# A change to a kernel

A Trainium2 kernel in raw Bass. Each change is traced through the code before it is run; then its result is given, and at the end why.

## The inputs

From the reference program:

~~~python
D_MODEL = 1024
BATCH = 1
SEQ = 256
DEPTH = 2
HEAD_DIM = 64
EPS = 1e-6
A_HEADS = 8
A_PATTERNS = ((128, 1), (512, 4), (2048, 16))
B_Q_HEADS = 8
B_KV_HEADS = 2
B_GROUP = B_Q_HEADS // B_KV_HEADS
B_WINDOW = 128
ATTN_BLOCK = 128
ROPE_THETA = 500000.0
ROT_DIM = HEAD_DIM // 4
C_HEADS = 8
C_KEY_DIM = D_MODEL // C_HEADS
C_VAL_DIM = D_MODEL // C_HEADS
C_CHUNK = 64
D_FF = (7 * D_MODEL) // 2
N_EXPERTS = 8
TOP_K = 2
MOE_BLOCK = 128
N_EVEN = (DEPTH + 1) // 2
N_ODD = DEPTH // 2
A_WIDTH = A_HEADS * HEAD_DIM
B_Q_WIDTH = B_Q_HEADS * HEAD_DIM
B_KV_WIDTH = B_KV_HEADS * HEAD_DIM
IN_ATTN = 3 * A_WIDTH + B_Q_WIDTH + 2 * B_KV_WIDTH
MIX_ATTN = A_WIDTH + B_Q_WIDTH
C_K_WIDTH = C_HEADS * C_KEY_DIM
C_V_WIDTH = C_HEADS * C_VAL_DIM
IN_REC = 2 * C_K_WIDTH + 2 * C_V_WIDTH
kernel_name = "hybrid_dilated_swa_hgrn2_moe"
~~~

The reference program's inputs, by name, type and shape:

~~~text
x: float32 [1, 256, 1024]
positions: int32 [1, 256]
g_mix: float32 [2, 1024]
g_ffn: float32 [2, 1024]
g_final: float32 [1024]
w_in_attn: float32 [1, 1024, 2304]
w_out_attn: float32 [1, 1024, 1024]
attn_sinks: float32 [1, 8]
w_in_rec: float32 [1, 1024, 4096]
rec_lower_bounds: float32 [2, 1024]
rec_norm_g: float32 [1, 1024]
w_out_rec: float32 [1, 1024, 1024]
w_gate_dense: float32 [1, 1024, 3584]
w_up_dense: float32 [1, 1024, 3584]
w_down_dense: float32 [1, 3584, 1024]
w_router: float32 [1, 1024, 8]
w_gate_moe: float32 [1, 8, 1024, 3584]
w_up_moe: float32 [1, 8, 1024, 3584]
w_down_moe: float32 [1, 8, 3584, 1024]
~~~

## The kernel

This version passes the check below. Parts that the changes do not touch are left out, as marked.

~~~python
from contextlib import ExitStack
import numpy as np
import concourse.bass as bass
from concourse import mybir
ALU = mybir.AluOpType
ACT = mybir.ActivationFunctionType
AX = mybir.AxisListType
F32 = mybir.dt.float32
F32R = mybir.dt.float32r
I32 = mybir.dt.int32
U32 = mybir.dt.uint32
U8 = mybir.dt.uint8
P = 128
TT = 2
TOK = P * TT
D = 1024
KC = D // P
EPS = 1e-6
HD = 64
AH, BH, KVH = 8, 8, 2
WIN_A, WIN_B = 128, 127
ROT = 16
THETA = 500000.0
CH = 8
FF = 3584
NE = 8
CAP = 128
UNIT = 2048
BLK = 512
RAW = 7
SPL = 3
FB = FF // BLK
FCH = FF // P
FFN_UNITS = 4 * FB + FCH // 2
LEAD = RAW + SPL
AHEAD = 3
LEVELS = 7
BIG = 3.0e38
SCALE = HD ** -0.5
GATE, UP, TR, YB = 0, 2, 4, 6
TB = (4, 5, 2, 3)
OWN = (2, 3, 4, 7)
OB = (5, 6, 4, 7)
SB, PB, VB = (0, 1), 2, (4, 5)
QKT = (0, 1, 2, 3, 6, 7, 3)
OUT_A = ((3, 6), (7, 0))
FILLER = {0: (6, 0, 0, 4), 1: (6, 1, 0, 4), 2: (7, 0, 0, 4), 3: (7, 1, 0, 4), 4: (8, 0, 0, 4), 5: (8, 1, 0, 4),
          8: (9, 0, 0, 2), 9: (9, 1, 0, 2), 11: (9, 0, 2, 4), 12: (9, 1, 2, 4),
          13: (10, 0, 0, 2), 14: (10, 0, 2, 4), 16: (10, 1, 0, 2), 17: (10, 1, 2, 4)}
SPLIT_AT = {2: 10, 4: 11, 8: 12, 16: 13}
LAST = ((TR, TR + 1), (GATE, UP))
OUT_R = ((0, 1), (6, 7))
class Tally:
    def __init__(self):
        self.count, self.per, self.var = {}, {}, None
    def at(self, key, less=0):
        c = self.count.get(key, 0) - less
        p = self.per.get(key, 0)
        return c if self.var is None or not p else self.var * p + c
    def step(self, key, by=1):
        self.count[key] = self.count.get(key, 0) + by
        return self.at(key)
    def enter(self, var, per):
        self.var, self.per, self.start = var, per, dict(self.count)
    def leave(self, rounds):
        for k in set(self.count) | set(self.per):
            got = self.count.get(k, 0) - self.start.get(k, 0)
            assert got == self.per.get(k, 0), (k, got, self.per.get(k, 0))
        self.count, self.var = dict(self.start), rounds
def spread(ap, dim, n):
    shape = list(ap.shape)
    assert shape[dim] == 1
    shape[dim] = n
    return ap.broadcast_to(shape)
def col_blocks(w, c0, n):
    v = w.rearrange("(k p) f -> p k f", p=P)
    return [v[:, h * 4:h * 4 + 4, c0:c0 + n] for h in range(2)]
def build(nc, x, positions, g_mix, g_ffn, g_final, w_in_attn, w_out_attn, attn_sinks, w_in_rec,
# ... lines 79 to 81 left out
    with ctx:
        def sb(name, shape, dt=F32):
            return ctx.enter_context(nc.sbuf_tensor(name, shape, dt))
        def sem(name):
            return ctx.enter_context(nc.semaphore(name))
# ... lines 87 to 89 left out
        X = sb("X", [P, TT, D])
        U = sb("U", [P, TT, D])
# ... lines 92 to 115 left out
        ST = sb("ST", [P, TOK], F32R)
# ... lines 117 to 130 left out
        bank = [ctx.enter_context(nc.psum_tensor(f"bank{i}", [P, BLK], F32)) for i in range(8)]
        def w_at(a, n):
            return work[:, a:a + n]
        NH = 2 * AH + BH + 2 * KVH + AH
# ... lines 135 to 149 left out
        V = w_at(11264, 2048).rearrange("p (t n) -> p t n", t=TT)
# ... lines 151 to 153 left out
        H = w_at(0, TT * FF).rearrange("p (t f) -> p t f", t=TT)
# ... lines 155 to 158 left out
        S = w_at(8704, TOK).rearrange("p (t c) -> p t c", t=TT)
        SL = w_at(8960, TOK).rearrange("p (t c) -> p t c", t=TT)
# ... lines 161 to 163 left out
        sent = nc.dram_tensor("sent", [(2 * NE + 1) * CAP, D], F32).ap()
        done = nc.dram_tensor("done", [2 * NE * CAP, D], F32).ap()
        outb = w_at(0, TT * D).rearrange("p (t n) -> p t n", t=TT)
        def outputs_at(t_part, h_part, j):
            return t_part[:, j, :] if j >= AH // 2 else h_part[:, j // 2, j % 2 * TOK:(j % 2 + 1) * TOK]
        def proj_place(nb, t, src):
            first = (0, AH, 28, 2 * AH, 2 * AH + BH)[nb]
            if nb == 3:
                return (proj[:, t, first:first + 8, :].rearrange("p (j a) d -> p a j d", a=2),
                        src[:].rearrange("p (a j d) -> p a j d", a=2, j=4))
            h = 4 if nb == 4 else 8
            return proj[:, t, first:first + h, :], src[:, 0:h * HD].rearrange("p (h d) -> p h d", h=h)
# ... lines 176 to 242 left out
        FILLS = {GATE: 4, GATE + 1: 3 + 1, UP: 4, UP + 1: 3 + 1, TR: 4, TR + 1: 3, YB: 1, YB + 1: 1}
        FULLS = {GATE + 1: 1, UP + 1: 1, TR: 4, TR + 1: 3}
        ROUND = dict([(f"fill{b}", c) for b, c in FILLS.items()] + [(f"full{b}", c) for b, c in FULLS.items()],
                     unit=FFN_UNITS)
        def level_bank(i, hf):
            return 4 + (1 + 2 * i + hf) % 4
        Y_FREED = (13, 14)
        ZEROED = 2 * NE - 1 + NE + 1
# ... lines 251 to 277 left out
            def expert_unit(u, e):
                if u >= 4 * FB:
                    return dv[:, bass.ds(e, 1), u - 4 * FB]
                b, h = u // 4, u % 2
                return (gv, uv)[u % 4 // 2][:, bass.ds(e, 1), 4 * h:4 * h + 4, b * BLK:(b + 1) * BLK]
# ... lines 283 to 302 left out
        def _(pool):
# ... lines 304 to 359 left out
            def link(ins):
                ins.then_inc(pool_seq, 1)
                seq[0] += 1
                pool.wait_ge(pool_seq, seq[0])
# ... lines 364 to 407 left out
            with pool.Fori(0, before) as i:
                pool.wait_ge(unit_done, i * FFN_UNITS + (U0 + 4 * FB + 1 - FFN_UNITS))
                pool.dma_start(xrow, sent_v[:, bass.ds(i + 1, 1), :]).then_inc(row_block, 16)
                pool.wait_ge(free[YB], i + Y_FREED[0] + 1)
                pool.wait_ge(free[YB + 1], i + Y_FREED[1] + 1)
                pool.dma_start(done_v[:, bass.ds(i, 1), :], ybuf).then_inc(y_stored, 16)
            pool.wait_ge(y_stored, before * 16 + 16)
# ... lines 415 to 422 left out
        def _(act):
            n = Tally()
            def link(ins):
                ins.then_inc(act_seq, 1)
                act.wait_ge(act_seq, n.step("seq"))
            def wait_full(b):
                n.step(f"fill{b}")
                act.wait_ge(full[b], n.step(f"full{b}"))
            def wait_units(k, *banks):
                saw_product(*banks)
                act.wait_ge(unit_done, unit_at(k))
            def unit_at(k):
                return k if n.var is None else n.var * FFN_UNITS + k
            def saw_product(*banks):
                for b in banks:
                    n.step(f"fill{b}")
            def drained(*banks):
                for b in banks:
                    act.wait_ge(free[b], n.at(f"fill{b}"))
            def saw(*banks):
                for b in banks:
                    n.step(f"fill{b}")
                    n.step(f"full{b}")
            def split_to(k):
                while n.count.get("u", 0) < k:
# ... lines 448 to 455 left out
                    for half, signal in ((slice(0, UNIT // 2), hi_half), (slice(UNIT // 2, UNIT), hi_done)):
                        if u == 1:
                            act.wait_ge(head_in if signal is hi_half else loaded[0], 16)
                        act.activation(w_hi[:, (u - 1) % SPL, half], raw[:, r, half], ACT.Copy).then_inc(signal, 1)
            act.dma_start(rows[0:16, :], g_mix.rearrange("l (k p) -> (l k) p", p=P)).then_inc(gain_in, 16)
# ... lines 461 to 468 left out
            def rms(k):
                for t in range(TT):
                    link(act.activation(U[:, t, :], X[:, t, :], ACT.Square, accum_out=ss[:, k, t:t + 1]))
                act.activation(ss[:, k, 2:4], ss[:, k, 0:2], ACT.Sqrt, scale=1.0 / D,
                               bias=epsc[:, 0:1]).then_inc(sq_done, 1)
            def t_hi_part(gain, first=None, parts=range(4)):
                for j in parts:
                    if j == 2 and first is not None:
                        split_to(first + 1)
                    wait_full(TB[j])
                    for c in range(2):
                        k = 2 * j + c
                        act.activation(t_hi[:, k, :], bank[TB[j]][:, c * TOK:(c + 1) * TOK], ACT.Copy,
                                       scale=col[:, gain + k:gain + k + 1]).then_inc(th_done, 1)
# ... lines 483 to 498 left out
            def place(nb, b):
                to, src = proj_place(nb, 0, bank[b])
                act.activation(to, src, ACT.Copy, scale=ss[:, 0, 4:5]).then_inc(free[b], 1)
            def qk_copy(j):
                c = min(2, 13 - 2 * j)
                act.activation(qkT[:, 2 * j:2 * j + c, :],
                               bank[QKT[j]][:, 0:c * TOK].rearrange("p (c n) -> p c n", c=c),
                               ACT.Copy).then_inc(free[QKT[j]], 1)
# ... lines 507 to 563 left out
            def out_proj(base, banks):
                split_to(base + 4)
                saw_product(*banks[0], *banks[1])
            def next_stage(k, gain, base, x_banks):
                split_to(base + 2)
                t_hi_part(gain, parts=(0, 1))
                if k < 3:
                    split_to(base + SPL)
                t_hi_part(gain, parts=(2, 3))
                drained(*x_banks)
                rms(k)
                act.wait_ge(rs_done, k + 1)
# ... lines 576 to 593 left out
            def hidden_hi(g):
                wait_full(TR + g % 2)
                act.activation(h_hi[:, g % 2, :], bank[TR + g % 2][:], ACT.Copy).then_inc(hh_done, 1)
            ffn_dense(13)
            next_stage(2, 8, 55, (YB, YB + 1, GATE, GATE + 1))
# ... lines 599 to 615 left out
            def evict(nb):
                saw_product(2 * nb % 4, 2 * nb % 4 + 1)
                act.wait_ge(unit_done, 63 + 2 * nb + 2)
                cs = slice(nb % 2 * BLK, (nb % 2 + 1) * BLK)
                for t in range(TT):
                    act.activation((V if nb < 2 else U)[:, t, cs], bank[2 * nb % 4 + t][:],
                                   ACT.Copy if nb < 2 else ACT.Silu,
                                   scale=ss[:, 2, 4 + t:5 + t]).then_inc(free[2 * nb % 4 + t], 1)
            def squares(t):
                for f4 in (2 * t, 2 * t + 1):
                    wait_full(OB[f4])
                    act.activation(sq[:, f4, :], bank[OB[f4]][:], ACT.Square).then_inc(osq_done, 1)
# ... lines 628 to 653 left out
            def gather_hi():
                for m, b in enumerate((GATE + 1, UP + 1)):
                    wait_full(b)
                    for c in range(4):
                        k = 4 * m + c
                        act.activation(t_hi[:, k, 0:CAP], bank[b][:, c * P:(c + 1) * P], ACT.Copy,
                                       scale=col[:, 24 + k:25 + k]).then_inc(th_done, 1)
# ... lines 661 to 664 left out
            def expert(last):
                act.activation(epsc[:, 2:3], epsc[:, 0:1], ACT.Silu)
                for b in range(FB):
                    split_to(U0 + 4 * b + 5)
                    wait_units(U0 + 4 * b + 2, GATE + b % 2)
                    act.activation(H[:, 0, b * BLK:(b + 1) * BLK], bank[GATE + b % 2][:],
                                   ACT.Silu).then_inc(free[GATE + b % 2], 1)
                    saw_product(UP + b % 2)
                    if last and b == 3:
                        wait_full(TR)
                        act.activation(ST[:], bank[TR][:, 0:TOK], ACT.Copy).then_inc(free[TR], 1)
                for g in range(2):
                    hidden_hi(g)
                split_to(U0 + 28 + SPL)
                if not last:
                    gather_hi()
                for g in range(2, 7):
                    split_to(U0 + 28 + 2 * (g - 2) + 2 + SPL)
                    hidden_hi(g)
                split_to(U0 + FFN_UNITS + (0 if last else AHEAD))
            with act.Fori(0, before) as i:
                n.enter(i, dict(ROUND, **{f"loaded{r}": 16 * FFN_UNITS // RAW for r in range(RAW)}, stored=16))
                expert(False)
                act.wait_ge(y_stored, n.step("stored", 16))
                wait_units(U0 + FFN_UNITS, YB, YB + 1)
                act.activation(ybuf[:, 0:BLK], bank[YB][:], ACT.Copy).then_inc(free[YB], 1)
                n.count["u"] = U0 + AHEAD
                n.leave(before)
            expert(True)
            act.activation(epsc[:, 2:3], epsc[:, 0:1], ACT.Sqrt)
            act.wait_ge(y_half, 1)
            act.activation(y_hi[0], bank[YB][:].rearrange("p (c n) -> p c n", c=4), ACT.Copy).then_inc(yh_done, 1)
            act.wait_ge(unit_done, unit_at(U0 + FFN_UNITS))
            act.activation(y_hi[1], bank[YB + 1][:].rearrange("p (c n) -> p c n", c=4), ACT.Copy).then_inc(yh_done, 1)
            saw_product(YB, YB + 1)
            def part_square(t, m):
                saw(LAST[t][m])
                drained(LAST[t][m])
                ms = slice(m * BLK, (m + 1) * BLK)
                act.activation(U[:, t, ms], X[:, t, ms], ACT.Square,
                               accum_out=ss[:, 4, 2 * m + t:2 * m + t + 1]).then_inc(part_sq, 1)
# ... lines 706 to 714 left out
        def _(dve):
            n = Tally()
            def link(ins):
                ins.then_inc(dve_seq, 1)
                dve.wait_ge(dve_seq, n.step("seq"))
            def wait_full(b):
                n.step(f"fill{b}")
                dve.wait_ge(full[b], n.step(f"full{b}"))
            def wait_units(k, *banks):
                saw_product(*banks)
                dve.wait_ge(unit_done, unit_at(k))
            def unit_at(k):
                return k if n.var is None else n.var * FFN_UNITS + k
            def saw_product(*banks):
                for b in banks:
                    n.step(f"fill{b}")
            def drained(*banks):
                for b in banks:
                    dve.wait_ge(free[b], n.at(f"fill{b}"))
            def saw(*banks):
                for b in banks:
                    n.step(f"fill{b}")
                    n.step(f"full{b}")
            def split_to(k):
                while n.count.get("u", 0) < k:
                    u = n.count["u"] = n.count.get("u", 0) + 1
                    n.step("unit")
                    s, r = (u - 1) % SPL, (u - 1) % RAW
                    for half, ready, signal in ((slice(0, UNIT // 2), hi_half, lo_half),
                                                (slice(UNIT // 2, UNIT), hi_done, lo_done)):
                        dve.wait_ge(ready, n.at("unit"))
                        dve.tensor_tensor(w_lo[:, s, half], raw[:, r, half], w_hi[:, s, half].bitcast(F32),
                                          ALU.subtract).then_inc(signal, 1)
            def inverse_rms(k):
                dve.wait_ge(sq_done, k + 1)
                dve.reciprocal(ss[:, k, 4:6], ss[:, k, 2:4]).then_inc(rs_done, 1)
                dve.wait_ge(rs_done, k + 1)
# ... lines 752 to 835 left out
            def place(nb, b):
                to, src = proj_place(nb, 1, bank[b])
                dve.tensor_scalar(to, src, ss[:, 0, 5:6], None, ALU.mult).then_inc(free[b], 1)
            def rotate(h0, h1, steps):
                x1, x2 = proj[:, :, h0:h1, 0:8], proj[:, :, h0:h1, 8:16]
                sin = spread(rope[:, 5].rearrange("p t (o d) -> p t o d", o=1), 2, h1 - h0)
                cos = spread(rope[:, 6].rearrange("p t (o d) -> p t o d", o=1), 2, h1 - h0)
                r = [rp[:, i, :, h0:h1, :] for i in range(4)]
                dve.tensor_tensor(r[0], x1, cos, ALU.mult).then_inc(rope_m, 1)
                dve.tensor_tensor(r[1], x2, sin, ALU.mult).then_inc(rope_m, 1)
                dve.tensor_tensor(r[2], x2, cos, ALU.mult).then_inc(rope_m, 1)
                dve.tensor_tensor(r[3], x1, sin, ALU.mult).then_inc(rope_m, 1)
                dve.wait_ge(rope_m, steps + 4)
                dve.tensor_tensor(x1, r[0], r[1], ALU.subtract).then_inc(roped, 1)
                dve.tensor_tensor(x2, r[2], r[3], ALU.add).then_inc(roped, 1)
            def qk_copy(j):
                dve.tensor_copy(qkT[:, 2 * j:2 * j + 2, :],
                                bank[QKT[j]][:].rearrange("p (c n) -> p c n", c=2)).then_inc(free[QKT[j]], 1)
# ... lines 854 to 874 left out
            for s in range(AH + BH + 3):
# ... lines 876 to 904 left out
                if 0 <= s - 1 < AH + BH:
                    h = s - 1
                    k, g = h % 3, h >= AH
                    dve.wait_ge(ex_ready, n.step("ex", 3 if g else 2))
                    if g:
                        link(dve.tensor_tensor(att[:, k, 4:6], att[:, k, 4:6], att[:, k, 8:10], ALU.add))
# ... lines 911 to 934 left out
            def add_halves(nb, banks):
                for c in range(2):
                    for t in range(TT):
                        cs = slice(c * 256, (c + 1) * 256)
                        xb = X[:, t, nb * BLK + c * 256:nb * BLK + (c + 1) * 256]
                        dve.tensor_tensor(xb, xb, bank[banks[t]][:, cs], ALU.add).then_inc(
                            free[banks[t]] if c else x_part, 1)
            def add_to_x(t, nb, b):
                xb = X[:, t, nb * BLK:(nb + 1) * BLK]
                dve.tensor_tensor(xb, xb, bank[b][:], ALU.add).then_inc(free[b], 1)
            def hidden_lo(g):
                wait_full(TR + g % 2)
                dve.wait_ge(hh_done, n.step("hh"))
                dve.tensor_tensor(h_lo[:, g % 2, :], bank[TR + g % 2][:], h_hi[:, g % 2, :].bitcast(F32),
                                  ALU.subtract).then_inc(free[TR + g % 2], 1)
            split_to(13)
            wait_units(12, *OUT_A[0])
# ... lines 952 to 962 left out
            def h_block(b, t, up_bank, gate_bank, rs=None):
                drained(gate_bank)
                hb = H[:, t, b * BLK:(b + 1) * BLK]
                if rs is None:
                    dve.tensor_tensor(hb, hb, bank[up_bank][:], ALU.mult).then_inc(free[up_bank], 1)
                else:
                    dve.scalar_tensor_tensor(hb, bank[up_bank][:], rs, hb, ALU.mult, ALU.mult).then_inc(free[up_bank], 1)
            base = 13
            for b in range(FB):
# ... lines 972 to 981 left out
                saw_product(GATE, GATE + 1)
                wait_units(base + 4 * b + 4, UP, UP + 1)
                for t in range(TT):
                    h_block(b, t, UP + t, GATE + t, ss[:, 1, 4 + t:5 + t])
            for g in range(2, 14):
                split_to(base + 28 + g - 2 + 1 + SPL)
                hidden_lo(g)
            dve.wait_ge(x_half, 1)
            saw_product(YB, GATE)
            add_halves(0, (YB, GATE))
            t_lo_part(8, parts=(0, 1))
            wait_units(base + FFN_UNITS, YB + 1, GATE + 1)
            add_halves(1, (YB + 1, GATE + 1))
            t_lo_part(8, parts=(2, 3))
            split_to(55 + SPL)
# ... lines 997 to 1004 left out
            def scale_rows(to, base, j, b):
                wait_units(base + j + 1, b)
                if base == 55 and j == 0:
                    saw_product(6)
                    for c, b in enumerate((0, 6)):
                        dve.tensor_tensor(to[:, c * TOK:(c + 1) * TOK], bank[b][:, 0:TOK], rs_row[:],
                                          ALU.mult).then_inc(free[b], 1)
                    return
                dve.tensor_tensor(to[:, j * BLK:(j + 1) * BLK].rearrange("p (c n) -> p c n", c=2),
                                  bank[b][:].rearrange("p (c n) -> p c n", c=2),
                                  spread(rs_row[:].rearrange("p (c n) -> p c n", c=1), 1, 2),
                                  ALU.mult).then_inc(free[b], 1)
            def forget(j):
                dve.wait_ge(sg_done, j + 1)
                for c in range(2):
                    hd = 2 * j + c
                    fc = fT[:, hd * TOK:(hd + 1) * TOK]
                    link(dve.tensor_scalar(fc, fc, lbc[:, 6, hd:hd + 1], lbc[:, 5, hd:hd + 1], ALU.mult, ALU.add))
                    dve.tensor_scalar(kT[:, hd * TOK:(hd + 1) * TOK], fc, -1.0, 1.0, ALU.mult,
                                      ALU.add).then_inc(fg_done, 1)
            def query(j):
                dve.wait_ge(sg_done, 4 + j + 1)
                js = slice(j * BLK, (j + 1) * BLK)
                if j == 0:
                    dve.wait_ge(zeroed, 16 * ZEROED)
                    dve.wait_ge(y_stored, 16)
                dve.tensor_tensor(aT[:, js], qT[:, js], kT[:, js], ALU.mult).then_inc(qk_done, 1)
                dve.wait_ge(qk_done, j + 1)
                dve.wait_ge(fg_done, 2 * (j + 1))
                dve.tensor_tensor(qT[:, js], qT[:, js], fT[:, js], ALU.mult).then_inc(qp_done, 1)
# ... lines 1035 to 1039 left out
            for j in range(4):
                scale_rows(qT, 59, j, 4 + j)
                if j:
                    query(j - 1)
                else:
                    forget(3)
                if j < 3:
                    split_to(60 + j + SPL)
            query(3)
            def own(j):
                wait_full(OWN[j])
                dve.tensor_tensor(aT[:, j * BLK:(j + 1) * BLK].rearrange("p (n c) -> p n c", c=P),
                                  spread(ident[:].rearrange("p (o c) -> p o c", o=1), 1, 4),
                                  bank[OWN[j]][:].rearrange("p (n c) -> p n c", c=P),
                                  ALU.mult).then_inc(free[OWN[j]], 1)
            def level(i, hf):
                lb = level_bank(i, hf)
                saw_product(lb)
                if i == 0:
                    dve.wait_ge(near_done, 4)
                else:
                    dve.wait_ge(lev_done, 2 * i + hf + 1)
                if i == LEVELS:
# ... lines 1063 to 1073 left out
                if i:
                    drained(level_bank(i - 1, hf))
                else:
                    dve.wait_ge(lev_done, hf + 1)
                    drained(*OWN)
# ... lines 1079 to 1085 left out
            for i in range(LEVELS + 1):
                for hf in range(2):
                    level(i, hf)
                if i in (2, 4, 6, 7):
                    split_to((65, 66, 67, 68)[i // 2 - 1 if i < 7 else 3] + SPL)
            def o_sums(t):
                for f4 in (2 * t, 2 * t + 1):
                    saw(OB[f4])
                    dve.wait_ge(osq_done, f4 + 1)
                    dve.reduce_sum(ss16[:, 0, t, 4 * (f4 % 2):4 * (f4 % 2) + 4],
                                   sq[:, f4, :].rearrange("p (h v) -> p h v", h=4), AX.X).then_inc(oss_done, 1)
            def o_scaled(hf):
                drained(2 * hf, 2 * hf + 1)
                for t in range(TT):
                    f4 = 2 * t + hf
                    for c in range(4):
                        hd = 4 * hf + c
                        uv = U[:, t, hd * P:(hd + 1) * P]
                        ins = dve.scalar_tensor_tensor(uv, bank[OB[f4]][:, c * P:(c + 1) * P],
                                                       ss16[:, 2, t, hd:hd + 1], uv, ALU.mult, ALU.mult)
                    ins.then_inc(free[OB[f4]], 1)
# ... lines 1107 to 1126 left out
            R = [rt[:, i] for i in range(12)]
# ... lines 1128 to 1171 left out
            def gather_lo():
                for m, b in enumerate((GATE + 1, UP + 1)):
                    wait_full(b)
                    dve.wait_ge(th_done, n.step("th", 4))
                    for c in range(4):
                        k = 4 * m + c
                        ins = dve.scalar_tensor_tensor(
                            t_lo[:, k, 0:CAP], bank[b][:, c * P:(c + 1) * P], col[:, 24 + k:25 + k],
                            t_hi[:, k, 0:CAP].bitcast(F32), ALU.mult, ALU.subtract)
                    ins.then_inc(free[b], 1)
            def scatter_add(t, banks):
                for m, b in enumerate(banks):
                    wait_full(b)
                    xb = X[:, t, m * BLK:(m + 1) * BLK]
                    dve.scalar_tensor_tensor(xb, bank[b][:], gl[:, t:t + 1], xb, ALU.mult,
                                             ALU.add).then_inc(free[b], 1)
# ... lines 1188 to 1190 left out
            def expert(last):
                for b in range(FB):
                    if b == FB - 1:
                        split_to(U0 + 4 * b + 5)
                        for g in range(2):
                            hidden_lo(g)
                    split_to(U0 + 4 * b + 7)
                    saw_product(GATE + b % 2)
                    wait_units(U0 + 4 * b + 4, UP + b % 2)
                    h_block(b, 0, UP + b % 2, GATE + b % 2)
                    if last and b == 3:
                        saw(TR)
                        dve.wait_ge(y_back, 16 * 2 * TT)
                    if last and b > 2:
                        r, t = (b - 3) // 2, (b - 3) % 2
                        link(dve.scalar_tensor_tensor(X[:, t, :], back[t][r], row_f[:, 3, t, r:r + 1], X[:, t, :],
                                                      ALU.mult, ALU.add))
                if not last:
                    gather_lo()
                for g in range(2, 7):
                    split_to(U0 + 28 + 2 * (g - 2) + 2 + SPL)
                    hidden_lo(g)
                split_to(U0 + FFN_UNITS + (0 if last else AHEAD))
            with dve.Fori(0, before) as i:
                n.enter(i, dict(ROUND, th=8, hh=7, stored=16))
                expert(False)
                dve.wait_ge(y_stored, n.step("stored", 16))
                wait_units(U0 + FFN_UNITS, YB, YB + 1)
                dve.tensor_copy(ybuf[:, BLK:D], bank[YB + 1][:]).then_inc(free[YB + 1], 1)
                n.count["u"] = U0 + AHEAD
                n.leave(before)
            expert(True)
            dve.wait_ge(last_done, TT + 1)
            saw_product(YB, YB + 1)
            for m in range(2):
                dve.wait_ge(yh_done, m + 1)
                dve.tensor_tensor(y_lo[m], bank[YB + m][:].rearrange("p (c n) -> p c n", c=4), y_hi[m].bitcast(F32),
                                  ALU.subtract).then_inc(free[YB + m], 1)
            for m in range(2):
                for t in range(TT):
# ... lines 1231 to 1249 left out
        def _(pe):
            n = Tally()
            def open_bank(b):
                last = n.at(f"fill{b}")
                n.step(f"fill{b}")
                if not (isinstance(last, int) and last == 0):
                    pe.wait_ge(free[b], last)
            def drained(*banks):
                for b in banks:
                    pe.wait_ge(free[b], n.at(f"fill{b}"))
            def unit():
                s = n.count.get("u", 0) % SPL
                n.count["u"] = n.count.get("u", 0) + 1
                pe.wait_ge(lo_half, n.step("unit"))
                return s
            def unit_rest():
                pe.wait_ge(lo_done, n.at("unit"))
            def triple(o, lh, ll, rh, rl, start, stop):
                pe.matmul(o, lh, rh, start=start, stop=False)
                pe.matmul(o, lh, rl, start=False, stop=False)
                return pe.matmul(o, ll, rh, start=False, stop=stop)
            def transposes(rows_of, halves=((), ()), parts=range(4), early=0):
                for j in parts:
                    if j % 2 == 0 and early:
                        pe.wait_ge(x_part, early)
                    elif j % 2 == 0 or early:
                        drained(*halves[j // 2])
                    open_bank(TB[j])
# ... lines 1278 to 1282 left out
                    last.then_inc(full[TB[j]], 1)
            def cols_block(banks, tiles, n_cols=BLK, units=2, fresh=()):
                for b in banks:
                    open_bank(b)
                for h in range(units):
                    if fresh:
                        drained(*fresh[h * len(fresh) // 2:(h + 1) * len(fresh) // 2])
                    col_unit(banks, tiles, h, units, n_cols)
            def col_unit(banks, tiles, h, units, n_cols=BLK):
                s = unit()
                for t in range(tiles):
                    last = col_half(banks, t, h, units, s, n_cols)
                last.then_inc(unit_done, 1)
            def col_half(banks, t, h, units, s, n_cols=BLK, mixed=False, ks=None):
                per = KC // units
                for k in ks or range(per):
                    if k == per // 2:
                        unit_rest()
                    kk = h * per + k
                    wsl = slice(k * n_cols, (k + 1) * n_cols)
                    a_hi, a_lo = t_hi[:, kk, :], t_lo[:, kk, :]
# ... lines 1304 to 1321 left out
            def qk_transposes(j):
                open_bank(QKT[j])
                for c in range(min(2, 13 - 2 * j)):
                    for t in range(TT):
                        hp = 2 * (2 * j + c)
                        last = pe.transpose(bank[QKT[j]][:, c * TOK + t * P:c * TOK + (t + 1) * P],
                                            proj[:, t, hp:hp + 2, :].rearrange("p h d -> p (h d)"), ident[:])
                last.then_inc(full[QKT[j]], 1)
            for nb in range(2):
                cols_block([2 * nb, 2 * nb + 1], TT, fresh=TB if nb == 0 else ())
            open_bank(4)
            open_bank(5)
# ... lines 1334 to 1340 left out
            def filler(s):
                u, t, k0, k1 = FILLER[s]
                if t == 0 and k0 == 0:
                    slot[0] = unit()
                if u in (6, 7):
# ... lines 1346 to 1348 left out
                elif u == 8:
                    if t == 0:
                        open_bank(3)
                    for k in range(KC):
# ... lines 1353 to 1355 left out
                        last = triple(bank[3][:, t * 256:(t + 1) * 256], t_hi[:, k, t * P:(t + 1) * P],
                                      t_lo[:, k, t * P:(t + 1) * P], w_hi[:, slot[0], ws], w_lo[:, slot[0], ws],
                                      k == 0, k == KC - 1)
                else:
                    if u == 9 and t == 0:
                        drained(VB[1])
                    if k0 == 0:
                        open_bank(OUT_A[u - 9][t])
                    last = col_half(OUT_A[u - 9], t, 0, 2, slot[0], mixed=True, ks=range(k0, k1))
                if t == 1 and k1 == 4:
                    last.then_inc(unit_done, 1)
            def scores(h):
                if h < AH:
                    qc, kc, half = h // 2, 4 + h // 2, h % 2
                else:
                    qc, kc, half = 8 + (h - AH) % 4, 12, (h - AH) // 4
                if h == 0:
# ... lines 1373 to 1382 left out
            for s in range(AH + BH + 3):
                if s < AH + BH and s != AH:
                    scores(s)
                if 0 <= s - 3 < AH + BH:
                    h = s - 3
                    b = VB[(h // 2) % 2]
                    vh = 28 + h if h < AH else 26 + (h - AH) // 4
                    if h == 0:
                        drained(4, 5)
                    drained(PB)
                    if h % 2 == 0:
                        open_bank(b)
                    o = bank[b][(h % 2) * HD:(h % 2 + 1) * HD, :]
                    pe.matmul(o[:, 0:TOK], proj[:, 0, vh, :], pT[:, h % 2, 0:TOK], start=True, stop=False)
                    pe.matmul(o[:, P:TOK], proj[:, 1, vh, :], pT[:, h % 2, TOK:3 * P], start=False,
                              stop=True).then_inc(pv_done, 1)
                if 0 <= s - 2 < AH + BH:
                    h = s - 2
                    pe.wait_ge(p_ready, 2 * (h + 1))
                    open_bank(PB)
                    for m in range(3):
                        last = pe.transpose(bank[PB][:, m * P:(m + 1) * P], sc[:, h % 3, m * P:(m + 1) * P],
                                            ident[:])
                    last.then_inc(full[PB], 1)
                if s == AH:
                    scores(s)
                if s == AH - 1:
                    pe.wait_ge(roped, 6)
                    qk_transposes(6)
                if s in FILLER:
                    filler(s)
                if s == 5:
                    pe.wait_ge(roped, 4)
                    qk_transposes(4)
                    qk_transposes(5)
            drained(VB[0])
            s = unit()
            for t in range(TT):
                col_half(OUT_A[0], t, 1, 2, s, ks=range(3))
            drained(VB[1])
            for t in range(TT):
                last = col_half(OUT_A[0], t, 1, 2, s, ks=range(3, 4))
            last.then_inc(unit_done, 1)
            s = unit()
            col_half(OUT_A[1], 0, 1, 2, s)
            transposes(X, OUT_A, parts=(0, 1))
            col_half(OUT_A[1], 1, 1, 2, s).then_inc(unit_done, 1)
            def hidden_transposes(g, tiles):
                open_bank(TR + g % 2)
                per = 4 // tiles
                for c in range(per):
                    for t in range(tiles):
                        f0 = (g * per + c) * P
                        last = pe.transpose(bank[TR + g % 2][:, (c * tiles + t) * P:(c * tiles + t + 1) * P],
                                            H[:, t, f0:f0 + P], ident[:])
                last.then_inc(full[TR + g % 2], 1)
            def down_units(g, tiles, ybanks, groups, split_end=False):
                drained(TR + g % 2)
                per = 4 // tiles
                for u in range(per // 2):
                    s = unit()
                    if split_end and u == per // 2 - 1:
                        for m in range(2):
                            for c in range(2):
                                if m < c:
                                    unit_rest()
                                hs = slice((u * 2 + c) * P, (u * 2 + c + 1) * P)
                                ws = slice(c * D + m * BLK, c * D + (m + 1) * BLK)
                                last = triple(bank[ybanks[m]][:], h_hi[:, g % 2, hs], h_lo[:, g % 2, hs],
                                              w_hi[:, s, ws], w_lo[:, s, ws], False, c == 1)
                            last.then_inc((y_half, unit_done)[m], 1)
                        continue
                    for c in range(2):
                        if c:
                            unit_rest()
                        cc = u * 2 + c
                        for t in range(tiles):
                            for m in range(2):
                                hs = slice((cc * tiles + t) * P, (cc * tiles + t + 1) * P)
                                ws = slice(c * D + m * BLK, c * D + (m + 1) * BLK)
                                fin = g == groups - 1 and cc == per - 1
                                last = triple(bank[ybanks[2 * t + m]][:], h_hi[:, g % 2, hs], h_lo[:, g % 2, hs],
                                              w_hi[:, s, ws], w_lo[:, s, ws], g == 0 and cc == 0, fin)
                    last.then_inc(unit_done, 1)
            open_bank(GATE + 1)
            drained(TB[0], TB[1])
            s = unit()
            col_half([GATE, GATE + 1], 1, 0, 2, s)
            transposes(X, OUT_A, parts=(2, 3))
            open_bank(GATE)
            col_half([GATE, GATE + 1], 0, 0, 2, s).then_inc(unit_done, 1)
            drained(TB[2], TB[3])
            col_unit([GATE, GATE + 1], TT, 1, 2)
            for b in range(FB):
                if b:
                    cols_block([GATE, GATE + 1], TT)
                cols_block([UP, UP + 1], TT)
                if b == FB - 2:
                    for g in range(2):
                        hidden_transposes(g, TT)
            for b in (YB, YB + 1, GATE, GATE + 1):
                open_bank(b)
            for g in range(13):
                down_units(g, TT, (YB, YB + 1, GATE, GATE + 1), 14)
                if g + 2 < 14:
                    if g + 2 == 12:
                        drained(UP, UP + 1)
                    hidden_transposes(g + 2, TT)
            x_halves = ((YB, GATE), (YB + 1, GATE + 1))
            drained(TR + 1)
            s = unit()
            for m in range(2):
                for c in range(2):
                    if m < c:
                        unit_rest()
                    for t in range(TT):
                        if m == c == t == 1:
                            transposes(X, x_halves, parts=(0, 1), early=2)
                        hs = slice((c * TT + t) * P, (c * TT + t + 1) * P)
                        ws = slice(c * D + m * BLK, c * D + (m + 1) * BLK)
                        last = triple(bank[x_halves[m][t]][:], h_hi[:, 1, hs], h_lo[:, 1, hs], w_hi[:, s, ws],
                                      w_lo[:, s, ws], False, c == 1)
                last.then_inc((x_half, unit_done)[m], 1)
            for first in (0, 4):
                for j in range(4):
                    if first == 0 and j == 2:
                        pe.wait_ge(row_done, 2)
                        open_bank(7)
                        pe.matmul(bank[7][:, 0:TOK], ones[:], rs_row[:], start=True, stop=True).then_inc(full[7], 1)
                    if first == j == 0:
                        s = unit()
                        for part in range(4):
                            if part == 1:
                                transposes(X, x_halves, parts=(2, 3), early=4)
                            drained(TB[part])
                            if part == 2:
                                unit_rest()
                            if part == 0:
                                open_bank(0)
                                open_bank(6)
                            for c in range(2):
                                for k in (2 * part, 2 * part + 1):
                                    ws = slice(k * 256 + c * P, k * 256 + (c + 1) * P)
                                    last = triple(bank[6 * c][:, 0:TOK], w_hi[:, s, ws], w_lo[:, s, ws],
                                                  t_hi[:, k, :], t_lo[:, k, :], k == 0, k == KC - 1)
                        last.then_inc(unit_done, 1)
                        continue
                    open_bank(first + j)
                    s = unit()
                    for c in range(2):
                        for k in range(KC):
                            if k == KC // 2 and c == 0:
                                unit_rest()
                            ws = slice(k * 256 + c * P, k * 256 + (c + 1) * P)
# ... lines 1537 to 1539 left out
            def level(i, hf):
                if i:
                    pe.wait_ge(qp_done, 4 + 2 * (i - 1) + hf + 1)
                    pe.wait_ge(kr_done, 2 * (i - 1) + hf + 1)
                else:
                    pe.wait_ge(near_done, 2 * hf + 2)
                lb = level_bank(i, hf)
# ... lines 1547 to 1549 left out
                elif i == LEVELS:
                    for c in range(4):
                        at = (4 * hf + c) * TOK
                        last = pe.matmul(bank[lb][:, c * P:(c + 1) * P], kT[:, at:at + P], qT[:, at + P:at + TOK],
                                         start=True, stop=True)
                else:
                    half = 1 << i
                    for c in range(8):
# ... lines 1558 to 1562 left out
            def own_products(j):
                pe.wait_ge(qk_done, j + 1)
                open_bank(OWN[j])
                pe.matmul(bank[OWN[j]][:], ones[:], aT[:, j * BLK:(j + 1) * BLK], start=True,
                          stop=True).then_inc(full[OWN[j]], 1)
            def level_pair(i):
                for hf in range(2):
                    level(i, hf)
            def outputs(t):
# ... lines 1572 to 1574 left out
                for hf in range(2):
                    b = OB[2 * t + hf]
                    open_bank(b)
                    for c in range(4):
# ... lines 1579 to 1581 left out
                        if t == 1:
                            pe.matmul(o, aX[:, vs], V[:, 0, vs], start=True, stop=False)
                        last = pe.matmul(o, aT[:, hd * TOK + t * P:hd * TOK + (t + 1) * P], V[:, t, vs],
                                         start=t == 0, stop=True)
# ... lines 1586 to 1588 left out
            for done in range(1, 33):
# ... lines 1590 to 1602 left out
                elif done == 4:
                    level_pair(0)
                elif 7 <= done <= 5 + 2 * LEVELS and done % 2 == 1:
                    level_pair((done - 5) // 2)
                elif done == 20:
# ... lines 1608 to 1627 left out
            def warm_up(count):
                s = n.count["u"] % SPL
                pe.wait_ge(lo_done, n.at("unit") + 1)
                for j in range(count):
                    pe.matmul(bank[YB][:], t_hi[:, j % 4, 0:P], w_hi[:, s, 0:BLK], start=True, stop=True)
            pe.wait_ge(wr_split, 1)
            open_bank(0)
            open_bank(1)
            for k in range(KC):
# ... lines 1637 to 1641 left out
                for t in range(TT):
                    for part in (t_hi, t_lo):
                        last = pe.matmul(bank[t][:, 0:2 * NE], part[:, k, t * P:(t + 1) * P], wr16[:, k, :],
                                         start=k == 0 and part is t_hi, stop=k == KC - 1 and part is t_lo)
                    if k == KC - 1:
                        last.then_inc(full[t], 1)
            open_bank(4)
            open_bank(5)
            warm_up(8)
            pe.wait_ge(mask_done, 1)
            pe.matmul(bank[4][:, 0:2 * NE], tri[:], mk[:, 1:3, :], start=True, stop=False)
            pe.matmul(bank[4][:, 0:2 * NE], ones[:], mk[:, 0:2, :], start=False, stop=True).then_inc(full[4], 1)
            pe.matmul(bank[5][:, 0:NE], ones[:], mk[:, 1, :], start=True, stop=False)
            pe.matmul(bank[5][:, 0:NE], ones[:], mk[:, 2, :], start=False, stop=True).then_inc(full[5], 1)
            warm_up(4)
            def gather():
                pe.wait_ge(s_done, TT)
                for m, b in enumerate((GATE + 1, UP + 1)):
                    open_bank(b)
                    for c in range(4):
                        k = 4 * m + c
                        for t in range(TT):
                            last = pe.matmul(bank[b][:, c * P:(c + 1) * P], X[:, t, k * P:(k + 1) * P],
                                             S[:, t, :], start=t == 0, stop=t == TT - 1)
                    last.then_inc(full[b], 1)
            def row_transposes():
                pe.wait_ge(row_block, n.step("row", 16))
                for m, b in enumerate((GATE + 1, UP + 1)):
                    open_bank(b)
                    for c in range(4):
                        k = 4 * m + c
                        last = pe.transpose(bank[b][:, c * P:(c + 1) * P], xrow[:, k * P:(k + 1) * P], ident[:])
                    last.then_inc(full[b], 1)
            gather()
            pe.wait_ge(rounds_in, 1)
            before = pe.value_load(nrounds[0:1, 1:2], min_val=NE - 1, max_val=2 * NE - 1)
            def expert(last):
                for b in range(FB):
                    cols_block([GATE + b % 2], 1, fresh=(GATE + 1, UP + 1) if b == 0 else ())
                    cols_block([UP + b % 2], 1)
                    if last and b == 2:
                        pe.wait_ge(last_done, TT)
                        open_bank(TR)
                        for t in range(TT):
                            one_hot = pe.transpose(bank[TR][:, t * P:(t + 1) * P], SL[:, t, :], ident[:])
                        one_hot.then_inc(full[TR], 1)
                    if b == FB - 2:
                        for g in range(2):
                            hidden_transposes(g, 1)
                if not last:
                    row_transposes()
                open_bank(YB)
                open_bank(YB + 1)
                for g in range(7):
                    down_units(g, 1, (YB, YB + 1), 7, split_end=last and g == 6)
                    if g + 2 < 7:
                        if g + 2 == 6:
                            drained(UP)
                        hidden_transposes(g + 2, 1)
            with pe.Fori(0, before) as i:
                n.enter(i, {k: c for k, c in dict(ROUND, row=16).items() if k[:4] != "full"})
                expert(False)
                n.count["u"] = U0
                n.leave(before)
            expert(True)
            for m in range(2):
                pe.wait_ge(yh_done, m + 1)
                for t in range(TT):
                    open_bank(LAST[t][m])
                    pe.matmul(bank[LAST[t][m]][:].rearrange("p (c n) -> p c n", c=4), ST[:, t * P:(t + 1) * P],
                              y_hi[m], start=True, stop=False)
                drained(YB + m)
                for t in range(TT):
                    pe.matmul(bank[LAST[t][m]][:].rearrange("p (c n) -> p c n", c=4), ST[:, t * P:(t + 1) * P],
                              y_lo[m], start=False, stop=True).then_inc(full[LAST[t][m]], 1)
_INS = ["x", "positions", "g_mix", "g_ffn", "g_final", "w_in_attn", "w_out_attn", "attn_sinks", "w_in_rec",
        "rec_lower_bounds", "rec_norm_g", "w_out_rec", "w_gate_dense", "w_up_dense", "w_down_dense",
        "w_router", "w_gate_moe", "w_up_moe", "w_down_moe"]
def kernel(**inputs):
    import numpy as _np
    import concourse.bacc as _bacc
    from concourse import mybir as _mybir
    from concourse.bass_utils import run_bass_kernel_spmd as _run
    nc = _bacc.Bacc("TRN2", target_bir_lowering=False, num_devices=1)
    arrays, args = {}, []
    for name in _INS:
        a = _np.ascontiguousarray(inputs[name])
        arrays[f"in_{name}_dram"] = a
        args.append(nc.dram_tensor(f"in_{name}_dram", a.shape, _mybir.dt.from_np(a.dtype), kind="ExternalInput").ap())
    shape = inputs["x"].shape
    out = nc.dram_tensor("out_0_dram", shape, _mybir.dt.float32, kind="ExternalOutput").ap()
    build(nc, *args, out)
    r = _run(nc, [arrays], core_ids=[0])
    return r.results[0]["out_0_dram"]
~~~

## The check

Each version is built for the chip and then run in the instruction-level simulator with its race detector on. The run must end, and the outputs must be finite and agree with the reference within bounds. A version can fail by a data race, a semaphore race, a deadlock, NaN or inf, wrong values, a read of memory that it has not written, or a refusal by the build. The simulator fills memory that was never written with NaN and refuses most reads of bytes that still belong to an earlier tile.

## Change 1, to the kernel above

~~~diff
--- before.py
+++ after.py
@@ -1436,7 +1436,7 @@
                         last = pe.transpose(bank[TR + g % 2][:, (c * tiles + t) * P:(c * tiles + t + 1) * P],
                                             H[:, t, f0:f0 + P], ident[:])
                 last.then_inc(full[TR + g % 2], 1)
-            def down_units(g, tiles, ybanks, groups, split_end=False):
+            def down_units(g, tiles, ybanks, groups, split_end=False, ahead=()):
                 drained(TR + g % 2)
                 per = 4 // tiles
                 for u in range(per // 2):
@@ -1456,6 +1456,9 @@
                         if c:
                             unit_rest()
                         cc = u * 2 + c
+                        if cc == per // 2:
+                            for later in ahead:
+                                hidden_transposes(later, tiles)
                         for t in range(tiles):
                             for m in range(2):
                                 hs = slice((cc * tiles + t) * P, (cc * tiles + t + 1) * P)
@@ -1482,12 +1485,13 @@
                         hidden_transposes(g, TT)
             for b in (YB, YB + 1, GATE, GATE + 1):
                 open_bank(b)
+            hidden_transposes(2, TT)
+            hidden_transposes(3, TT)
             for g in range(13):
-                down_units(g, TT, (YB, YB + 1, GATE, GATE + 1), 14)
-                if g + 2 < 14:
-                    if g + 2 == 12:
-                        drained(UP, UP + 1)
-                    hidden_transposes(g + 2, TT)
+                if g == 10:
+                    drained(UP, UP + 1)
+                down_units(g, TT, (YB, YB + 1, GATE, GATE + 1), 14,
+                           ahead=(g + 2, g + 3) if g % 2 == 0 and 2 <= g <= 10 else ())
             x_halves = ((YB, GATE), (YB + 1, GATE + 1))
             drained(TR + 1)
             s = unit()
@@ -1690,14 +1694,15 @@
                             hidden_transposes(g, 1)
                 if not last:
                     row_transposes()
+                hidden_transposes(2, 1)
+                hidden_transposes(3, 1)
                 open_bank(YB)
                 open_bank(YB + 1)
                 for g in range(7):
-                    down_units(g, 1, (YB, YB + 1), 7, split_end=last and g == 6)
-                    if g + 2 < 7:
-                        if g + 2 == 6:
-                            drained(UP)
-                        hidden_transposes(g + 2, 1)
+                    if g == 4:
+                        drained(UP)
+                    down_units(g, 1, (YB, YB + 1), 7, split_end=last and g == 6,
+                               ahead={2: (4, 5), 4: (6,)}.get(g, ()))
             with pe.Fori(0, before) as i:
                 n.enter(i, {k: c for k, c in dict(ROUND, row=16).items() if k[:4] != "full"})
                 expert(False)
~~~

### Trace

1. The hunks, in order.
 - Hunk 1: `down_units` gains a parameter `ahead=()`.
 - Hunk 2: inside `down_units`, at `cc == per // 2`, each group in `ahead` gets `hidden_transposes(later, tiles)`. This touches banks TR and TR+1 (4, 5), `H`, `full`/`free` of those banks and the `fill` tallies.
 - Hunk 3 (dense FFN): `hidden_transposes(2, TT)` and `(3, TT)` are issued before group 0's down units. Later groups come in pairs from even g = 2 to 10. `drained(UP, UP + 1)` moves to the head of g == 10.
 - Hunk 4 (MoE expert): the same, with groups 2 and 3 before `open_bank(YB)`, then `{2: (4, 5), 4: (6,)}`, and `drained(UP)` at g == 4.
 - No line of the ACT or DVE streams is altered.

2. Group coverage. In the dense part 2 and 3 come first, then g = 2, 4, 6, 8, 10 bring 4..13, so each of 0..13 appears once. With tiles = 2, `per` = 2, so `cc == 1` occurs at u = 0, c = 1, after `unit_rest()`. In the MoE part 0, 1, 2, 3, 4, 5 and 6 each appear once. There `per` = 4, so `cc == 2` is u = 1, c = 0. `ROUND` has fill4: 4 and fill5: 3. Groups 0, 2, 4, 6 and 1, 3, 5 match those totals, so the tally assertion in `leave` holds.

3. Is H written before the moved transposes read it? A dense group covers chunks 2g and 2g+1, so groups 2 and 3 read columns 512..1023, block 1. `cols_block([UP, UP + 1])` for block 2 opened the UP banks, which waits on `free` from block 1's `h_block`. Groups 12 and 13 read block 6, and `drained(UP, UP + 1)` at g == 10 stands before them. In the MoE part group g reads block g. Blocks 2 and 3 are covered by opening UP and UP+1 for blocks 4 and 5, and group 6 follows `drained(UP)` at g == 4. For group 5, DVE runs `h_block` 5 before `hidden_lo(0)` in its b = 6 trip, and the second filling of TR waits for that `hidden_lo(0)`. The reads of H are ordered.

4. Is the PSUM overwrite ordered? `hidden_transposes(2)` calls `open_bank(TR)`: it takes the tally before incrementing and waits `free[b] >= last`. Let F be the fills of TR up to and including group 0. The wait is `free[4] >= F`, met by `hidden_lo(0)`'s `.then_inc(free[TR + g % 2], 1)`. The tally is then F + 1. Bank 4 is not overwritten early; group 3 does the same in bank 5.

5. What does `down_units(0)` wait for now? Its first line is `drained(TR + g % 2)`, which is `pe.wait_ge(free[4], n.at("fill4"))`. Before the change the tally there was F, meaning that group 0's halves were split. After the change, group 2 has been filled in program order, so the tally is F + 1. PE therefore waits, ahead of group 0's first product, for the increment that `hidden_lo(2)` makes. Can DVE reach `hidden_lo(2)` without group 0's product?

6. DVE's dense loop is `for g in range(2, 14): split_to(base + 28 + g - 2 + 1 + SPL); hidden_lo(g)`, with `base = 13` and `SPL = 3`. For g = 2 this is `split_to(45)`, and only then `hidden_lo(2)`. On DVE, unit u writes `w_lo[:, (u - 1) % SPL, half]` after `ready` (`hi_half`, then `hi_done`) reaches u; those come from ACT's split of unit u into `w_hi[:, (u - 1) % SPL, half]`. Unit 45 uses slot 44 % 3 = 2. Unit 42 uses slot 41 % 3 = 2 as well.

7. Which unit is unit 42? Dense FFN units start after 13; 4 * FB = 28 of them are gate and up units, giving 41. Unit 42 is the one `unit()` in `down_units(0)`, with `unit_done` becoming 42 at its last matmul. ACT's reuse wait in `split_to` is partly left out. DVE's printed body has only the `ready` waits before rewriting `w_lo`. A three-slot ring that passes has to hold unit 45 back until PE has read unit 42, and the choice of `+ SPL` in this printed `split_to` fits exactly that. So `split_to(45)` needs `unit_done >= 42`.

8. The cycle, with numbers. PE is at `wait_ge(free[4], F + 1)` ahead of unit 42. `free[4] = F + 1` is posted by `hidden_lo(2)`. `hidden_lo(2)` stands on DVE's in-order queue behind the w_lo writes of unit 45. Those wait for ACT's split of unit 45, which waits for unit 42 on PE. The PE wait itself stands before `unit()`, so no matmul of group 0 is issued. Can another increment lift `free[4]`? In this phase bank 4 is filled only by hidden groups, and each fill has one `hidden_lo` increment, so the count stays at F. Nothing breaks the cycle.

9. Would it be well if the hold on unit 45 were absent? `hidden_hi(2)` and `hidden_lo(2)` write `h_hi[:, 0, :]` and `h_lo[:, 0, :]`, the slot `g % 2` that group 0's product still has to read. PE would then use group 2's halves for group 0. That branch also fails, but step 7's ring rule makes the stop the reachable one.

10. The MoE part. `hidden_transposes(2, 1)` precedes `down_units(0)`, and DVE stands at `split_to(U0 + 28 + 2 + SPL)` before `hidden_lo(2)`. That requires U0 + 30 units done, which are group 0's two down units. ACT prints the same `split_to` before its `hidden_hi(g)`. The same cycle stands there, but the dense FFN is met first.

11. Weighing. Coverage, the H reads and the bank reuse close. The `drained` at the head of `down_units` now names a later fill, and that fill's evacuation is queued behind group 0's weight unit. This does not depend on timing, and it stops the first layer's dense FFN before any output is written. The forecast is a deadlock among PE, DVE and ACT, with the less likely alternative of wrong data in the two-slot `h_hi`/`h_lo` buffer.

Verdict before the run: it deadlocks (chance of passing: 3 in 100).

### Result

The version deadlocked.

~~~text
DeadlockException: Deadlock detected!
simulate(): machine quiescent with 22 timeline(s) still parked — deadlock:
  core 0 I-1329: parked on SemWait { wait: SyncWait { sync_type: semaphore, id: 120, ant_name: Some("unit_done"), wait_mode: sem_ge_imm, wait_value: Some(42), wait_reg: None }, receive_overhead_ns: 8 }
  core 0 I-151: parked on SemWait { wait: SyncWait { sync_type: semaphore, id: 117, ant_name: Some("lo_done"), wait_mode: sem_ge_imm, wait_value: Some(45), wait_reg: None }, receive_overhead_ns: 0 }
  core 0 I-2977: parked on SemWait { wait: SyncWait { sync_type: semaphore, id: 118, ant_name: Some("hi_half"), wait_mode: sem_ge_imm, wait_value: Some(45), wait_reg: None }, receive_overhead_ns: 7 }
  core 0 I-5698: parked on SemWait { wait: SyncWait { sync_type: semaphore, id: 133, ant_name: Some("free4"), wait_mode: sem_ge_imm, wait_value: Some(9), wait_reg: None }, receive_overhead_ns: 12 }
  core 0 I-726: parked on SemWait { wait: SyncWait { sync_type: semaphore, id: 160, ant_name: Some("fg_done"), wait_mode: sem_ge_imm, wait_value: Some(4), wait_reg: None }, receive_overhead_ns: 35 }
[cut]
~~~

## Trying a fix

Steps 5 to 8 found it: PE is parked on `free4` at 9, group 2's fill, before group 0's unit. ACT parks on `unit_done` 42, DVE on `hi_half` 45. The drain must name group g's own fill; the MoE calls share that line. The message is cut.

~~~diff
--- before.py
+++ after.py
@@ -1428,6 +1428,8 @@
             transposes(X, OUT_A, parts=(0, 1))
             col_half(OUT_A[1], 1, 1, 2, s).then_inc(unit_done, 1)
+            filled = {}
             def hidden_transposes(g, tiles):
                 open_bank(TR + g % 2)
+                filled[g] = n.count[f"fill{TR + g % 2}"]
                 per = 4 // tiles
                 for c in range(per):
@@ -1438,5 +1440,6 @@
                 last.then_inc(full[TR + g % 2], 1)
             def down_units(g, tiles, ybanks, groups, split_end=False, ahead=()):
-                drained(TR + g % 2)
+                key = f"fill{TR + g % 2}"
+                pe.wait_ge(free[TR + g % 2], n.at(key, n.count[key] - filled[g]))
                 per = 4 // tiles
                 for u in range(per // 2):
~~~

Group 0 now waits for 8, which `hidden_lo(0)` supplies, so unit 42 can run; every later group likewise waits only for its own split. The early transposes stay. The halves' two slots then rest on `split_to(45)` and its successors holding ACT and DVE until the older group's product is done. This is printed for DVE and the MoE part, but only likely for ACT's left-out dense loop, the main risk. Tally totals are unchanged. Chance of passing: 86 in 100.

The patched version passed the check.

The pass confirms that both feed-forward parts run to the end with right values; the patched version was not run on a chip. It cures the fault and adds no order: each `down_units` waits for the increment that follows the split of its own group's fill, and all the early transposes stay. Nothing is given up, and no other printed place needs mending. That ACT parks on `unit_done` rests on left-out lines of its `split_to`, as does the forecast's view of its dense loop. The MoE part was not tested alone.

## Why change 1 failed

The rule comes from the code: a wait whose target is a running tally names every fill issued before it, in program order. The original filled group g + 2 only after `down_units(g)`, so its tally named group g. A chip would hang too, since the waits are ordinary semaphores; the Trainium skill's debugging page lists unsatisfiable waits as a cause of hangs.

The trace in hindsight. Step 5 decided it, with 6 to 8 closing the cycle.

Step 7 rested on the left-out part of ACT's `split_to`, and inferred the slot-reuse wait from the `+ SPL` pattern. The message supports that wait, which makes step 9's branch without the hold moot. The same hold keeps the two `h_hi`/`h_lo` slots safe in the patched version.

Step 10 named the same cycle in the MoE part. The failing run did not reach it, because the dense FFN stops first; the patched version removes it through the same line of `down_units`. Odd dense groups from 3 to 11 would have met the same wait, since their partner g + 2 is filled one group earlier.

To carry over. When a change issues a bank's next fill before a wait that takes its target from a running fill count, recompute that target: it now includes the later fill. Then check whether the evacuation of that fill is queued behind work that the waiting engine has still to do.
